# A change to a kernel

A Trainium2 kernel in Tile. Each change is traced through the code before it is run; then its result is given, and at the end why.

## The inputs

From the reference program:

~~~python
D_MODEL = 1024
BATCH = 1
SEQ = 2048
DEPTH = 1
CHUNK = 64
D_MIX = D_MODEL
D_SSM = D_MIX // 2
D_ATT = D_MIX - D_SSM
SSM_GROUP = 16
N_SSM_GROUPS = D_SSM // SSM_GROUP
SSM_STATE = 64
HEAD_DIM = 64
N_HEADS = D_ATT // HEAD_DIM
LEFT_CHUNKS = 8
BAND = (LEFT_CHUNKS + 1) * CHUNK
MAX_REL = 128
D_FF = -(-8 * D_MODEL // (3 * 256)) * 256
D_IN = D_SSM + 3 * D_ATT
EPS = 1e-6
DT_MIN = 1e-3
DT_MAX = 1e-1
kernel_name = "hymba_s5_chunked_attention_block"
_drawn_inputs = setup_inputs
def setup_inputs(seed: int = 0) -> dict:
    key = jax.random.key(seed)
    ks = jax.random.split(key, 24)
    f32 = jnp.float32
    L, G, P, H = DEPTH, N_SSM_GROUPS, SSM_STATE, SSM_GROUP
    def nrm(k, shape, scale):
        return jax.random.normal(k, shape, f32) * scale
    def gain(k, n):
        return 1.0 + 0.05 * jax.random.normal(k, (L, n), f32)
    lam_re = -0.5 + 0.01 * jax.random.normal(ks[3], (L, G, P), f32)
    lam_im = math.pi * jnp.arange(P, dtype=f32)[None, None, :] + 0.01 * jax.random.normal(ks[4], (L, G, P), f32)
    log_dt = jax.random.uniform(ks[5], (L, G), f32, math.log(DT_MIN), math.log(DT_MAX))
    return {
        "x": jax.random.normal(ks[0], (BATCH, SEQ, D_MODEL), f32),
        "norm_mix_g": gain(ks[1], D_MODEL),
        "w_in": nrm(ks[2], (L, D_MODEL, D_IN), D_MODEL ** -0.5),
        "ssm_lam_re": lam_re,
        "ssm_lam_im": lam_im,
        "ssm_log_dt": log_dt,
        "ssm_b_re": nrm(ks[6], (L, G, P, H), (2.0 * H) ** -0.5),
        "ssm_b_im": nrm(ks[7], (L, G, P, H), (2.0 * H) ** -0.5),
        "ssm_c_re": nrm(ks[8], (L, G, H, P), (2.0 * P) ** -0.5),
        "ssm_c_im": nrm(ks[9], (L, G, H, P), (2.0 * P) ** -0.5),
        "ssm_d": nrm(ks[10], (L, G, H), 1.0),
        "ssm_w_glu": nrm(ks[11], (L, D_SSM, D_SSM), D_SSM ** -0.5),
        "ssm_b_glu": nrm(ks[12], (L, D_SSM), 0.02),
        "attn_rel_bias": nrm(ks[13], (L, N_HEADS, 2 * MAX_REL + 1), 0.5),
        "norm_ssm_out_g": gain(ks[14], D_SSM),
        "norm_att_out_g": gain(ks[15], D_ATT),
        "w_out": nrm(ks[16], (L, D_MIX, D_MODEL), D_MIX ** -0.5),
        "norm_ffn_g": gain(ks[17], D_MODEL),
        "w_gate": nrm(ks[18], (L, D_MODEL, D_FF), D_MODEL ** -0.5),
        "w_up": nrm(ks[19], (L, D_MODEL, D_FF), D_MODEL ** -0.5),
        "w_down": nrm(ks[20], (L, D_FF, D_MODEL), D_FF ** -0.5),
        "norm_final_g": 1.0 + 0.05 * jax.random.normal(ks[21], (D_MODEL,), f32),
    }
def setup_inputs(seed=0):
    import zlib
    import numpy as np
    out = dict(_drawn_inputs(seed))
    spreads = {}
    factors = {'ssm_lam_re': 200.0,
     'ssm_b_glu': 8.0,
     'ssm_lam_im': 35.184,
     'ssm_log_dt': 40.232,
     'ssm_b_re': 49.168,
     'ssm_b_im': 49.328,
     'ssm_c_re': 49.432,
     'ssm_c_im': 49.312}
    for name, (base, spread) in spreads.items():
        noise = np.random.default_rng([zlib.crc32(name.encode()), seed]).standard_normal(out[name].shape)
        drawn = base * np.exp(spread * noise) if base else spread * noise
        out[name] = __import__('jax').numpy.asarray(drawn.astype(out[name].dtype))
    for name, factor in factors.items():
        out[name] = (out[name] * factor).astype(out[name].dtype)
    return out
~~~

## The kernel

This version passes the check below. Parts that the changes do not touch are left out, as marked.

~~~python
import math
from contextlib import ExitStack
from itertools import chain, cycle, islice
import concourse.bass as bass
import concourse.tile as tile
from concourse import mybir
from concourse.masks import make_identity
F32 = mybir.dt.float32
F32R = mybir.dt.float32r
I32 = mybir.dt.int32
AF = mybir.ActivationFunctionType
ALU = mybir.AluOpType
AX = mybir.AxisListType
P = 128
SEQ, D = 2048, 1024
KT = D // P
DS = 512
NG, CH, NS = 32, 16, 64
NPR = NG // 2
L = 8
NC = SEQ // L
GB, GP = 4, 2
H, HD = 8, 64
SB = 512
NSB = SEQ // SB
FF = 2816
NF = FF // P
HALF = 1024
EPS = 1e-6
LAG = 2
WB = 3
OPEN, GSTART = 119, 122
R1 = 13
SGB = 2
ON_POOL = 2, 5, 7
RA1, RA2 = 2, 12
QS = 4, 5, 6, 7, 0, 1, 2, 3
HTA = -12, -9
HTS = -8, -6
HTP = 2
LIGHT = 0.8
SL = 1
LPH = 2
V0 = 0, 4
DB, XB = 3, 2
SW = 15
CUT = -8, -2, 2, 7, 13, 19, 24
CUTL = -8, -2, 2, 7, 13, 19, 23
ORDER = "sptf"
PINA = True
YL = 8
YX = 9
X1B = 6
TAIL = (0, 512), (512, 256), (768, 256)
MAGIC = 12582912.0
F2 = NF // 2
SB_, CB_, GB_ = 5, 5, 10
DG = 3
DGROUPS = (3, 3, 3, 2), (3, 3, 3)
LATER = 230
TAILF = 9, 10, 20, 21
class Ordered:
    def __init__(self, tc):
        self.tc = tc
    def matmul(self, *a, **b):
        return self.tc.keep_in_program_order(self.tc.nc.tensor.matmul(*a, **b))
    def transpose(self, *a, **b):
        return self.tc.keep_in_program_order(self.tc.nc.tensor.transpose(*a, **b))
class Pinned:
    def __init__(self, tc, eng):
        self.tc, self.eng = tc, eng
    def __getattr__(self, name):
        f = getattr(self.eng, name)
        return lambda *a, **b: self.tc.keep_in_program_order(f(*a, **b))
class K:
    def __init__(self, tc, io):
        self.tc, self.nc, self.io = tc, tc.nc, io
        self.n = 0
        self.te = Ordered(tc)
        self.ta = self.te if PINA else tc.nc.tensor
        self.V, self.A, self.Q = (Pinned(tc, e) for e in (tc.nc.vector, tc.nc.scalar, tc.nc.sync))
    def pk(self):
        return self.tc.alloc_tile_pool(name="pk", bufs=1, side="right", reuse_waits="tile")
    def t(self, pool, tag, shape, dt=F32, **kw):
        self.n += 1
        return pool.tile(list(shape), dt, tag=tag, name=f"{tag}_{self.n}", **kw)
def f32(ap):
    return ap.bitcast(F32)
def newton(k, pool, ps, n, w, V=None):
    V = V or k.nc.vector
    v, f, y, o = (k.t(pool, t, [P, w], bufs=2) for t in ("nv", "nf", "ny", "no"))
    V.tensor_scalar(v[:], ps, 1.0 / n, EPS, op0=ALU.mult, op1=ALU.add)
    V.tensor_copy(f[:], v[:].bitcast(I32))
    V.tensor_scalar(f[:], f[:], -0.5, 1597463007.0, op0=ALU.mult, op1=ALU.add)
    V.tensor_copy(y[:].bitcast(I32), f[:])
    V.tensor_scalar(v[:], v[:], -0.5, None, op0=ALU.mult)
    for a, b in ((y, o), (o, y), (y, o)):
        V.tensor_tensor(f[:], a[:], a[:], op=ALU.mult)
        V.tensor_tensor(f[:], f[:], v[:], op=ALU.mult)
        V.scalar_tensor_tensor(b[:], f[:], 1.5, a[:], op0=ALU.add, op1=ALU.mult)
    return o
def tok_sums(k, te, ps, c, sq):
    for i in range(4):
        te.matmul(ps[:, c + i : c + i + 1], sq[:, i * P : (i + 1) * P], k.ones[:], start=True, stop=True)
def spread(k, te, pb, o, c):
    for i in range(4):
        te.transpose(pb[:, i * P : (i + 1) * P], o[:, c + i : c + i + 1].to_broadcast([P, P]), k.ident[:])
def rstd_steps(k, te, psum, pool, tag, sq, n, out, **kw):
    nt = out.shape[-1] // P
    ps = k.t(psum, *tag, **kw)
    sqs = sq if isinstance(sq, list) else [sq]
    for i in range(nt):
        for m, sq in enumerate(sqs):
            te.matmul(ps[:, i : i + 1], sq[:, i * P : (i + 1) * P], k.ones[:], start=m == 0, stop=m == len(sqs) - 1)
    with k.tc.high_priority():
        o = newton(k, pool, ps[:, :nt], n, nt)
    yield
    pb = k.t(psum, *tag, **kw)
    for i in range(nt):
        te.transpose(pb[:, i * P : (i + 1) * P], o[:, i : i + 1].to_broadcast([P, P]), k.ident[:])
    k.nc.scalar.copy(out, pb[:, : nt * P])
    yield
def mm3(te, out, whi, wlo, xhi, xlo, first, last, **kw):
    te.matmul(out, whi, xhi, start=first, stop=False, **kw)
    te.matmul(out, whi, xlo, start=False, stop=False, **kw)
    te.matmul(out, wlo, xhi, start=False, stop=last, **kw)
def split(k, hi, lo, raw, lo_eng=None, hi_eng=None):
    nc = k.nc
    (hi_eng or nc.scalar).copy(hi, raw)
    (lo_eng or nc.gpsimd).tensor_tensor(lo, raw, f32(hi), op=ALU.subtract)
def ssm_prologue(k, ident, S):
    tc, nc, io = k.tc, k.nc, k.io
    V = nc.vector
    with tc.tile_pool(name="pro", bufs=1) as p:
# ... lines 135 to 148 left out
        def sm(dt=F32):
            cnt[0] += 1
            return k.t(p, f"s{cnt[0]}", [P, NPR], dt)
        def ts(in0, s1, s2=None, op0=ALU.mult, op1=ALU.add):
            o = sm()
            if s2 is None:
                V.tensor_scalar(o[:], in0[:], s1, None, op0=op0)
            else:
                V.tensor_scalar(o[:], in0[:], s1, s2, op0=op0, op1=op1)
            return o
        def tt(a, b, op):
            o = sm()
            V.tensor_tensor(o[:], a[:], b[:], op=op)
            return o
        def stt(a, s, b, op0, op1):
            o = sm()
            V.scalar_tensor_tensor(o[:], a[:], s, b[:], op0=op0, op1=op1)
            return o
        def rnd(a, s):
            m = ts(a, s, MAGIC, ALU.mult, ALU.add)
            return ts(m, MAGIC, None, ALU.subtract)
        def poly(r, cs):
            o = ts(r, cs[0], cs[1])
            for c in cs[2:]:
                o = tt(o, r, ALU.mult)
                o = ts(o, c, None, ALU.add)
            return o
        def pow2(kk):
            f = ts(kk, 127.0, 8388608.0, ALU.add, ALU.mult)
            i = sm(I32)
            V.tensor_copy(i[:], f[:])
            return i
# ... lines 181 to 225 left out
        V.reciprocal(rden[:], den[:])
        a1 = ts(ar, 1.0, None, ALU.subtract)
        fr = tt(tt(tt(a1, lr, ALU.mult), tt(ai, li, ALU.mult), ALU.add), rden, ALU.mult)
        fi = tt(tt(tt(ai, lr, ALU.mult), tt(a1, li, ALU.mult), ALU.subtract), rden, ALU.mult)
        def cmul(our, oui, xr, xi, yr, yi, shape, neg=False, eng=V, tag="cm"):
            n = math.prod(shape)
            w = 576 if eng is V else 64
            ops = (ALU.add, ALU.subtract) if neg else (ALU.subtract, ALU.add)
            def v(m):
                a = k.t(p, tag + m, [P, w])[:, :n]
                if len(shape) == 3:
                    return a.rearrange("p (a b c) -> p a b c", a=shape[0], b=shape[1])
                return a.rearrange("p (a b) -> p a b", a=shape[0])
# ... lines 239 to 243 left out
        def transposes(pk, b_, wt):
            bst = k.t(pk, "bst", [P, 8, 2, NS], bufs=2)
            for q in range(4):
                ps = k.t(k.pro_psum, "pp", [P, 512])[:].rearrange("p (a b) -> p a b", a=4)
                for c in range(2):
                    k.te.transpose(ps[:, c, :], wt[c][:, q].rearrange("p j c -> p (j c)"), ident[:])
                nc.scalar.copy(bst[:, 2 * q : 2 * q + 2].rearrange("p g c n -> p c g n"), ps[:, :2].rearrange("p c (g n) -> p c g n", g=2))
                if q % 2:
                    yield
            nc.gpsimd.dma_start(S["bst"][b_], bst[:].rearrange("p g c n -> p (g c n)"))
        bbr, bbi = k.t(p, "bbr", [P, NPR, CH]), k.t(p, "bbi", [P, NPR, CH])
        def bc(a, n):
            return a.unsqueeze(2).to_broadcast([P, NPR, n])
# ... lines 257 to 261 left out
        V.tensor_copy(pi[:, :, 1:2], ai[:].unsqueeze(2))
        def extend(tr, ti, base, n, **kw):
            def b(a):
                return a[:, :, base : base + 1].to_broadcast([P, NPR, n])
            o = 1 if tr.shape[2] == 9 else 0
            cmul(tr[:, :, base + 1 : base + 1 + n], ti[:, :, base + 1 : base + 1 + n],
                 tr[:, :, o : o + n], ti[:, :, o : o + n], b(tr), b(ti), [NPR, n], **kw)
        extend(pr, pi, 1, 1)
        extend(pr, pi, 2, 2)
        extend(pr, pi, 4, 4)
        def pc(a, qs, n):
            return a[:, qs, :n].unsqueeze(3).to_broadcast([P, 4, n, CH])
        def rc(a, qs):
            return a[:, qs, L - 1 :: -1].unsqueeze(3).to_broadcast([P, 4, L, CH])
        def cc(a, qs, n):
            return a[:, qs].unsqueeze(2).to_broadcast([P, 4, n, CH])
# ... lines 278 to 280 left out
        yield
        def products(out, n, xr, xi, yr, yi, neg):
            ops = (ALU.add, ALU.subtract) if neg else (ALU.subtract, ALU.add)
            t1, t2 = (k.t(p, m, [P, 576])[:, : 64 * n].rearrange("p (a b c) -> p a b c", a=4, b=n) for m in ("cm1", "cm2"))
            for o, op, y1, y2 in ((out[0], ops[0], yr, yi), (out[1], ops[1], yi, yr)):
                k.V.tensor_tensor(t1, xr, y1, op=ALU.mult)
                yield
                k.V.tensor_tensor(t2, xi, y2, op=ALU.mult)
                yield
                k.V.tensor_tensor(o, t1, t2, op=op)
                yield
        def pair(n):
            ts = [k.t(p, f"vw{i}", [P, 576], bufs=4)[:, : 64 * n] for i in range(2)]
            return ts, [t.rearrange("p (a b c) -> p a b c", a=4, b=n) for t in ts]
        for b_ in range(4):
            qs = slice(4 * b_, 4 * b_ + 4)
            _, vt = pair(9)
            yield from products(vt, 9, pc(pr, qs, 9), pc(pi, qs, 9), cc(cr, qs, 9), cc(ci, qs, 9), True)
            for g2 in range(2):
                for c in range(2):
# ... lines 301 to 303 left out
        for b_ in range(4):
            qs = slice(4 * b_, 4 * b_ + 4)
            _, wt = pair(L)
            yield from products(wt, L, rc(pr, qs), rc(pi, qs), cc(bbr, qs, L), cc(bbi, qs, L), False)
            wts.append(wt)
        a8 = S["a8"]
        G, kw = nc.gpsimd, dict(eng=nc.gpsimd, tag="cp")
        G.tensor_copy(a8[:, 0, :, 0:1], pr[:, :, 8:9])
        G.tensor_copy(a8[:, 1, :, 0:1], pi[:, :, 8:9])
        for b_ in (0, 1, 3):
            extend(a8[:, 0], a8[:, 1], b_, b_ + 1, **kw)
        G.tensor_copy(a8[:, :, :, 8:9], a8[:, :, :, 7:8])
        for b_ in (0, 1, 3):
            extend(a8[:, 0, :, 8:], a8[:, 1, :, 8:], b_, b_ + 1, **kw)
        for n, e in enumerate((0, 7, 15)):
            G.tensor_scalar(S["sw"][:, n, 0, :], a8[:, 1, :, e], -1.0, None, op0=ALU.mult)
# ... lines 320 to 331 left out
        for b_ in range(4):
            vgs.append(k.t(pk, "vg", [P, 8, P], bufs=4))
            nc.sync.dma_start(vgs[b_][:], S["v"].rearrange("q g c n m -> (c n) (q g) m")[:, 8 * b_ : 8 * b_ + 8, :P])
        yield
# ... lines 336 to 350 left out
RING = "hi0x", "lo0x", "hi1x", "lo1x", "hi2x", "lo2x", "xt", "xt"
def u_phase(k, ident, S, aw, front):
    tc, nc, io = k.tc, k.nc, k.io
    with ExitStack() as cx:
        po = cx.enter_context(tc.tile_pool(name="uo", side="right", bufs=1, reuse_waits="tile"))
        p1 = cx.enter_context(tc.tile_pool(name="u1", side="right", bufs=1, reuse_waits="tile"))
        psum = cx.enter_context(tc.tile_pool(name="ups", bufs=6, space=bass.MemoryType.PSUM, reuse_waits="tile"))
        psum2 = cx.enter_context(tc.tile_pool(name="ups2", bufs=2, space=bass.MemoryType.PSUM, reuse_waits="tile"))
        k.pro_psum = psum2
        wh, wl = k.t(p1, "wuh", [P, KT, DS], F32R), k.t(p1, "wul", [P, KT, DS], F32R)
        rsn = S["rsn"][:].rearrange("p (c j) -> p j c", j=L)
        te, V, A, Q = k.te, k.V, k.A, k.Q
        X, ST, pbs = {}, {}, {}
        def ring(q):
            return k.t(aw, RING[q], [P, SB], bufs=2 if q > 5 else 1)
        def pair(b, q):
            pool, x = (po, "o") if b % 2 else (aw, "")
            return tuple(k.t(pool, f"{n}{q}{x}", [P, 512], F32R) for n in ("hi", "lo"))
        def load(b):
            xts = [ring(q) for q in range(KT)]
            for q, xt in enumerate(xts):
                Q.dma_start(xt[:], io["xp"][q * P : (q + 1) * P, 2 * b : 2 * b + 2, :].rearrange("p j c -> p (j c)"))
            return xts
        def operands(b, xts, work=0, each=None):
            X[b] = []
            for q, xt in enumerate(xts):
                hi, lo = pair(b, q)
                A.copy(hi[:], xt[:])
                V.tensor_tensor(lo[:], xt[:], f32(hi[:]), op=ALU.subtract)
                X[b].append((hi, lo))
                do(work)
                if each:
                    each(q)
# ... lines 384 to 399 left out
        def squares(b):
            ST[b] = ss = k.t(p1, "ss", [P, 4], bufs=4)
            for i in range(2):
                xn = k.t(aw, "w", [P, 2, D], bufs=WB)
                Q.dma_start(xn[:], io["x"].rearrange("(h p j) d -> j h p d", p=P, j=L)[2 * b + i].rearrange("h p d -> p h d"))
                for h in range(2):
                    A.activation(xn[:, h], xn[:, h], AF.Square, accum_out=ss[:, 2 * i + h : 2 * i + h + 1])
        def mm(b, f, ps, q):
            fs = slice(f * P, (f + 1) * P)
            mm3(te, ps[:], wh[:, q, fs], wl[:, q, fs], X[b][q][0][:], X[b][q][1][:], q == 0, q == KT - 1)
        def sums(b):
            ST[b] = newton(k, p1, ST[b][:], D, 4, V)
        def spread_(b):
            ps = k.t(psum2, "pp", [P, 512])
            spread(k, te, ps, ST[b], 0)
            pbs[b] = pb = k.t(p1, "pb", [P, 512], bufs=3)
            A.copy(pb[:], ps[:])
            A.copy(rsn[:, 2 * b : 2 * b + 2, :], pb[:].rearrange("p (j c) -> p j c", j=2))
        def evac(b, f, ps):
            us = k.t(p1, "us", [P, 2, NC], bufs=4)
            V.tensor_tensor(us[:], ps[:].rearrange("p (j c) -> p j c", j=2), pbs[b][:].rearrange("p (j c) -> p j c", j=2), op=ALU.mult)
            nc.gpsimd.dma_start(S["u"][f * P : (f + 1) * P, 2 * b : 2 * b + 2, :], us[:])
        def group(b, f, roots=None):
            ps = k.t(psum, "ps", [P, 512])
            for q in range(KT):
                if q == 4 and roots is not None:
                    spread_(roots)
                mm(b, f, ps, q)
            return ps
        def evacs(b, pss):
            for f in range(4):
                evac(b, f, pss[f])
        pss = [k.t(psum, "ps", [P, 512]) for _ in range(4)]
        pro = ssm_prologue(k, ident, S)
        def do(n):
            for _ in range(n):
                next(pro)
# ... lines 437 to 449 left out
        held = now + [group(1, 2), group(1, 3)]
# ... lines 451 to 458 left out
        held = now + [group(2, 2), group(2, 3, 2)]
# ... lines 460 to 468 left out
def ssm_unit(k, p, psum, S, b, eng):
    nc = k.nc
    F = GB * CH
    U = k.t(p, "U", [P, GB, NC])
    def load(out, in_):
        ins = nc.sync.dma_start(out, in_)
        if b == 0:
            k.tc.keep_in_program_order(ins)
# ... lines 477 to 488 left out
    X = k.t(p, "X", [P, 2, GP, NC])
    for q in range(GP):
        ps = k.t(psum, "pj", [P, 2, NC], bufs=2)
# ... lines 492 to 501 left out
    def step(dst, src, e, n):
        ar = a8[:, 0, qs, (0, 7, 15)[e]].unsqueeze(1).to_broadcast([P, 2, GP]).unsqueeze(3).to_broadcast([P, 2, GP, n])
        aw = S["sw"][:, e, :, qs].unsqueeze(3).to_broadcast([P, 2, GP, n])
        t = k.t(p, "st1", [P, 2, GP, NC // 8])
        t2 = k.t(p, "st2", [P, 2, GP, NC // 8])
        eng.tensor_tensor(t[:, :, :, :n], src, ar, op=ALU.mult)
        eng.tensor_tensor(t2[:, :, :, :n], src[:, ::-1], aw, op=ALU.mult)
        eng.tensor_tensor(dst, dst, t[:, :, :, :n], op=ALU.add)
        eng.tensor_tensor(dst, dst, t2[:, :, :, :n], op=ALU.add)
    def carry(dst, end, i0, n):
        for c in range(2):
            for e in range(2):
                t = k.t(p, "fx", [P, GP, NC // 8, 7])[:, :, :n]
                pw = a8[:, c if e == 0 else 1 - c, qs, i0 : i0 + 7].unsqueeze(2).to_broadcast([P, GP, n, 7])
                eng.tensor_tensor(t, end[:, e].unsqueeze(3).to_broadcast([P, GP, n, 7]), pw, op=ALU.mult)
                eng.tensor_tensor(dst[:, c], dst[:, c], t, op=ALU.subtract if e == 1 and c == 0 else ALU.add)
            yield
# ... lines 519 to 532 left out
    XG = k.XG
# ... lines 534 to 539 left out
    Y = k.t(p, "X", [P, GB, NC])
    for q in range(GP):
        ps = k.t(psum, "pj", [P, 2, NC], bufs=2)
# ... lines 543 to 551 left out
SSM_N = YL + GP + 7 + 7 + 3 + 4  + YX + GP
class Unit:
    def __init__(self, gen, n, s0, s1, pre=0, done=0, light=1):
        self.gen, self.n, self.s0, self.s1, self.pre, self.done = gen, n, s0, s1, pre, done
        self.room = lambda a, b: sum(light if s % 4 == LPH else 1 for s in range(a, b))
    def advance(self, s):
        if s < self.s0 - self.pre:
            return
        want = 1
        if s >= self.s0:
            want += math.ceil((self.n - 1) * self.room(self.s0, s + 1) / self.room(self.s0, self.s1) - 1e-9)
        if s >= self.s1 - 1:
            want = self.n + 1
        while self.done < want:
            self.done += 1
            if next(self.gen, self) is self:
                self.done = 1 << 30
def att_phase(k, ident, S):
    tc, nc, io = k.tc, k.nc, k.io
    with ExitStack() as cx:
        aw = tc.alloc_tile_pool(name="aw", reuse_waits="tile", bufs=1, side="right")
        hT, vts, qk, keep = {}, {}, {}, {}
        def load_w(sb, n):
            w = k.t(aw, "w", [P, 2, 1024], F32R, bufs=WB)
            if sb == 0:
                raw = k.t(aw, "raw", [P, 1024], bufs=2)
                pin = n in (0, 4)
                (k.Q if pin else nc.sync).dma_start(raw[:], io["w_qk"][n] if n < 8 else io["w_v"][n - 8])
                split(k, w[:, 0], w[:, 1], raw[:], k.V if pin else k.wlo_eng, k.A if pin else None)
                keep[n] = w
            else:
                nc.sync.dma_start(f32(w[:]), S["ws"][n])
            return w[:, 0], w[:, 1]
        def keep_w(n):
            if n in keep:
                (k.Q if n in (0, 4) else nc.sync).dma_start(S["ws"][n], f32(keep.pop(n)[:]))
        def hT_unit(sb, q0=0, q1=KT):
# ... lines 589 to 591 left out
            V, A, Q = (k.V, k.A, k.Q) if sb == 0 else (nc.vector, nc.scalar, nc.sync)
            def load(q):
                if q < q1:
                    x = RING[q] if sb == 0 and q < 2 * DB else None
                    xts[q] = k.t(aw, x, [P, SB]) if x else k.t(aw, "xt", [P, SB], bufs=XB)
                    Q.dma_start(xts[q][:], io["xt"][q * P : (q + 1) * P, ts])
# ... lines 598 to 600 left out
            def low(q):
                V.tensor_tensor(lo[q][:], xts[q][:], f32(hi[q][:]), op=ALU.subtract)
# ... lines 603 to 658 left out
        QK_N = 1 + 2 * KT
# ... lines 660 to 684 left out
        V_N = 1 + 4 * 4
# ... lines 686 to 688 left out
        def load_nb(h):
            nb = k.t(aa, "nb", [P, 640], bufs=2)
            nc.sync.dma_start(nb[:], S["nbm"][h])
            return nb
# ... lines 693 to 760 left out
        def pv_scale(st):
            sb, pr, _, _ = st
            ya, rb = yas[sb, pr], rbs.pop((sb, pr))
            pb = k.t(psum, "pj", [P, 512], bufs=2)
            for i in range(4):
                k.ta.transpose(pb[:, i * P : (i + 1) * P], rb[:, i].rearrange("p h d -> p (h d)"), ident[:])
            nc.vector.tensor_tensor(ya[:], ya[:], pb[:], op=ALU.mult)
            nc.sync.dma_start(S["ya"][sb, pr * P : (pr + 1) * P, :], ya[:])
        st_head, yas, sums, rbs = {}, {}, {}, {}
        steps = [(sb, pr, hh, qp) for sb in range(NSB) for pr in range(4) for hh in range(2) for qp in range(4)]
        first = qk_unit(0, 0)
        def table():
            corner = k.t(aw, "corner", [64, 64])
            nc.gpsimd.memset(corner[:], 1e30)
            k.Q.dma_start(S["nbm"][:], bass.AP(S["nb"].tensor, S["nb"].offset + 1, [[768, H], [1, P], [1, 640]]))
            for m in range(2):
                k.Q.dma_start(S["nbm"][:, m * 64 : m * 64 + 64, m * 576 : m * 576 + 64].rearrange("h p c -> p h c"), corner[:].unsqueeze(1).to_broadcast([64, H, 64]))
        def operands():
            for _ in hT_unit(0):
                pass
            table()
        pro = u_phase(k, ident, S, aw, (lambda: next(first), operands))
        pfs = cx.enter_context(tc.tile_pool(name="apf", bufs=2, space=bass.MemoryType.PSUM, reuse_waits="tile"))
        pps = k.pro_psum = tc.alloc_tile_pool(name="apro", bufs=6, space=bass.MemoryType.PSUM, reuse_waits="tile")
# ... lines 785 to 791 left out
        pv = cx.enter_context(tc.tile_pool(name="av", reuse_waits="tile", bufs=8))
        aa = cx.enter_context(tc.tile_pool(name="aa", reuse_waits="tile", bufs=1))
        sp = tc.alloc_tile_pool(name="ssm", reuse_waits="tile", bufs=1)
        psum = cx.enter_context(tc.tile_pool(name="aps", bufs=1, space=bass.MemoryType.PSUM, reuse_waits="tile"))
        psum2 = cx.enter_context(tc.tile_pool(name="aps2", bufs=1, space=bass.MemoryType.PSUM, reuse_waits="tile"))
        units = []
        for sb in range(NSB):
            g0 = sb * 32
            C = CUT if sb < NSB - 1 else CUTL
# ... lines 801 to 810 left out
        N = len(steps)
# ... lines 812 to 831 left out
PY, PZ = 8, 1
MIX_N = 17 + PY + PZ
def mix_phase(k, S, bank):
    tc, nc, io = k.tc, k.nc, k.io
    te = k.te
    with ExitStack() as cx:
        rx = ExitStack()
        my = rx.enter_context(tc.tile_pool(name="my", reuse_waits="tile", bufs=1, side="right"))
        mz = rx.enter_context(tc.tile_pool(name="mz", reuse_waits="tile", bufs=1, side="right"))
# ... lines 841 to 844 left out
        BIG = ("big", [P, 1024])
        W, Wg = {}, {}
        def load_wg():
            for q in range(4):
                wgh, wgl = Wg[q] = k.t(my, f"wgh{q}", [P, DS], F32R), k.t(my, f"wgl{q}", [P, DS], F32R)
                raw = k.t(mz, "sg", [P, DS], bufs=SGB)
                nc.sync.dma_start(raw[:], io["w_glu"][q * P : (q + 1) * P, :])
                split(k, wgh[:], wgl[:], raw[:], nc.vector)
        def load_wo(n, pool, tag, **kw):
            raw = k.t(pool, tag, [P, 1024], **kw)
            nc.sync.dma_start(raw[:], io["w_out"][QS[n] * P : (QS[n] + 1) * P, :])
            return raw
        def split_wo(raws):
            for n, q in enumerate(QS):
                W[q] = k.t(mx, f"woh{q}", [P, D], F32R), k.t(mx, f"wol{q}", [P, D], F32R)
                raw = raws[n] if n < len(raws) else load_wo(n, wr, "xt")
                split(k, W[q][0][:], W[q][1][:], raw[:], nc.vector if n % 2 else nc.gpsimd)
        def squares(src):
            sq = k.t(mz, "sq", [P, SB], bufs=2)
            for f in range(4):
                if f == 0:
                    nc.scalar.activation(sq[:], src[f], AF.Square)
                else:
                    t = k.t(mz, "sg", [P, SB], bufs=SGB)
                    nc.scalar.activation(t[:], src[f], AF.Square)
                    (nc.gpsimd if f == 2 else nc.vector).tensor_tensor(sq[:], sq[:], t[:], op=ALU.add)
            return sq
# ... lines 872 to 892 left out
        def load_a(b, sb):
            b.ya = [k.t(mw, f"ya{f}", [P, SB])[:] for f in range(4)]
            for f in range(4):
                nc.sync.dma_start(b.ya[f], S["ya"][sb, f * P : (f + 1) * P])
            b.sqa = squares(b.ya)
        def glu(b, bank, late=False):
            def by8(a):
                return a.rearrange("p (a b) -> p a b", a=L)
# ... lines 901 to 919 left out
        def rstd1(b, c, ps):
            tok_sums(k, te, ps, 0, b.sqs if c else b.sqa)
            with tc.high_priority():
                b.o[c] = newton(k, mz, ps[:, :4], DS, 4)
        def rstd2(b, c, pb):
            for f, (y, g) in enumerate(zip((b.ya, b.ys)[c], (ga, gs)[c : c + 1] * 4)):
                nc.vector.scalar_tensor_tensor(y, y, g[:, f : f + 1], pb, op0=ALU.mult, op1=ALU.mult)
        def big():
            return k.t(psum, *BIG)
        def norm(b, n):
            ps = big()
            pcs = [ps[:, 512 * c : 512 * c + 512] for c in range(2)]
            if n:
                for c in range(2):
                    spread(k, te, pcs[c], b.o[c], 0)
            for c in range(2):
                (rstd2 if n else rstd1)(b, c, pcs[c])
        def mixed(b, c):
            for n, (q, y) in enumerate(zip(QS[4 * c : 4 * c + 4], (b.ya, b.ys)[c])):
                mt = k.t(mx, f"m{q}", [P, 2, SB], F32R)
                mh, ml = b.m[q] = mt[:, 0], mt[:, 1]
                split(k, mh, ml, y, nc.gpsimd if n % 2 else nc.vector)
# ... lines 942 to 966 left out
        def next_block(sb):
            b = load(sb)
            load_a(b, sb)
            for _ in glu(b, big):
                pass
            return b
        def pre_tiles():
            while True:
                for f in range(4):
                    for m in "hl":
                        yield k.t(my, f"g{m}{f}", [P, SB])
                t = k.t(my, "yr", [P, 4, L, 128])[:].rearrange("p a b c -> p (a b c)")
                for i in range(8):
                    yield t[:, i * SB : (i + 1) * SB]
        load_wg()
        yield
        mw = rx.enter_context(tc.tile_pool(name="mw", reuse_waits="tile", bufs=2, side="right"))
        wr = rx.enter_context(tc.tile_pool(name="wr", reuse_waits="tile", bufs=2, side="right"))
# ... lines 985 to 1000 left out
        def bk():
            nonlocal psum
            psum = k.psum
            return bank() if psum is None else big()
# ... lines 1005 to 1008 left out
        psum, mx = k.psum, k.mx
# ... lines 1010 to 1015 left out
        for sb in range(NSB):
# ... lines 1017 to 1030 left out
            for n in range(4):
# ... lines 1032 to 1038 left out
                if n in (0, 1) and xr:
                    next(xr)
                if n in (1, 2) and sb + 1 < NSB:
                    norm(nxt, n - 1)
                for _ in range(PRE0.get((sb, n), 0)):
                    next(pre)
                if (sb, n) == (NSB - 1, 1):
                    rx.close()
                    k.ga1 = tc.alloc_tile_pool(name="ga1", reuse_waits="tile", bufs=1, side="right")
                    k.gr = tc.alloc_tile_pool(name="gr", reuse_waits="tile", bufs=2, side="right")
                    wr = cx.enter_context(tc.tile_pool(name="wr2", reuse_waits="tile", bufs=2, side="right"))
                    k.hT = build(k, S, 0, k.ga1, EARLY)
            if sb < NSB - 1:
                xr = rstd_steps(k, te, psum, k.mf, BIG, b.sa[:], D, S["rsn"][:, sb * SB : (sb + 1) * SB])
            if sb == 1:
                pre = pre_steps(k, S, 0, pre_tiles().__next__, True)
            k.last = b.sa[:]
            b = nxt
B11, B21, T2, T1, T3, B22, T4 = range(7)
EARLY, LATE = (B11, T1, T2, B21, T3), (B22, T4)
PRE0 = {(2, 1): 1, (2, 2): 1, (2, 3): 1, (3, 0): 2, (3, 1): 1}
def in_turn(n, load, first, second):
    for q in range(n + 1):
        if q:
            second(q - 1)
        if q < n:
            load(q)
            yield
            first(q)
        yield
def weight_steps(k, S, tile, tile1):
    nc = k.nc
    V = nc.vector
    st = {}
    def put(f, n, a):
        nc.sync.dma_start(S["wc"][f, n], a[:])
    def load(f):
        st[f] = []
        for r, c in ((0, 0), (0, 1), (F2, 0), (F2, 1)):
            a = tile()
            nc.sync.dma_start(a[:], k.io["w_down"][(f + r) * P : (f + r + 1) * P, c * 512 : (c + 1) * 512])
            st[f].append(a)
    def first(f):
        a11, a21, a12, a22 = st[f]
        for n, a in ((B11, a11), (B21, a12), (T4, a22)):
            put(f, n, a)
        s1 = tile1()
        V.tensor_tensor(s1[:], a21[:], a22[:], op=ALU.add)
        put(f, T1, s1)
        V.tensor_tensor(a21[:], a11[:], a21[:], op=ALU.subtract)
        put(f, T3, a21)
        st[f].append(s1)
    def second(f):
        a11, _, a12, _, s1 = st.pop(f)
        V.tensor_tensor(a11[:], s1[:], a11[:], op=ALU.subtract)
        put(f, T2, a11)
        V.tensor_tensor(a12[:], a12[:], a11[:], op=ALU.subtract)
        put(f, B22, a12)
    for m, f in enumerate(TAILF):
        k.Q.dma_start(S["wt"][m], k.io["w_down"][f * P : (f + 1) * P, :])
    yield from in_turn(F2, load, first, second)
def pre_steps(k, S, hf, tile, deep, tile1=None):
    nc = k.nc
    V = nc.vector
    t0 = hf * HALF
    st = {}
    def put(q, n, b):
        nc.sync.dma_start(S["hc"][hf, n, :, q], b)
    def load(q):
        st[q] = []
        for r, c in ((0, 0), (0, 1), (4, 0), (4, 1)):
            b = tile()[:]
            ts = slice(t0 + c * 512, t0 + c * 512 + 512)
            nc.sync.dma_start(b, S["x1"][(q + r) * P : (q + r + 1) * P, ts])
            st[q].append((b, q + r, ts))
    def first(q):
        for b, r, ts in st[q]:
            V.scalar_tensor_tensor(b, b, k.gf[:, r : r + 1], S["rsn"][:, ts], op0=ALU.mult, op1=ALU.mult)
        b11, b12, b21, b22 = st[q] = [b for b, _, _ in st[q]]
        for n, b in ((B11, b11), (B21, b21), (B22, b22)):
            put(q, n, b)
        t = (tile1 or tile)()[:]
        V.tensor_tensor(t, b12, b11, op=ALU.subtract)
        put(q, T1, t)
        V.tensor_tensor(b12, b22, b12, op=ALU.subtract)
        put(q, T3, b12)
        st[q].append(t)
    def second(q):
        b11, b12, b21, b22, t = st.pop(q)
        V.tensor_tensor(b22, b22, t, op=ALU.subtract)
        put(q, T2, b22)
        V.tensor_tensor(b21, b21, b22, op=ALU.subtract)
        put(q, T4, b21)
# ... lines 1132 to 1137 left out
    else:
        yield from in_turn(4, load, first, second)
def build(k, S, hf, pool, ns):
    hT = {}
    for n in ns:
        hi, lo = hT[n] = tuple(k.t(pool, f"{m}{n}", [P, 4, 512], F32R) for m in ("hi", "lo"))
        with k.tc.high_priority():
            for q in range(4) if hf == 0 else (slice(0, 4),):
                k.nc.sync.dma_start(f32(lo[:, q]), S["hc"][hf, n, :, q])
        for q in range(4):
            split(k, hi[:, q], lo[:, q], f32(lo[:, q]), k.nc.gpsimd if q % 2 else k.nc.vector)
    return hT
def gate_up_phase(k, S):
    tc, nc, io = k.tc, k.nc, k.io
    V, te = nc.vector, k.te
    with ExitStack() as cx:
        ga = cx.enter_context(tc.tile_pool(name="ga", reuse_waits="tile", bufs=1, side="right"))
        gp = cx.enter_context(tc.tile_pool(name="gp", reuse_waits="tile", bufs=4))
        g2 = cx.enter_context(tc.tile_pool(name="g2", reuse_waits="tile", bufs=2))
        gb = cx.enter_context(tc.tile_pool(name="gb", reuse_waits="tile", bufs=1))
        psum = {n: cx.enter_context(tc.tile_pool(name=f"gps{n}", bufs=b, space=bass.MemoryType.PSUM, reuse_waits="tile")) for n, b in (("W", 2), ("X", 3), ("Y", 3))}
        def bank(n):
            return k.t(psum[n], n, [P, 512])
        xr = rstd_steps(k, te, psum["X"], k.mf, ("X", [P, 512]), k.last, D, S["rsn"][:, (NSB - 1) * SB :])
        raws = cycle((k.gr,) * 2 + (g2,) * 2)
        class Proj:
# ... lines 1164 to 1169 left out
                def s(x, y, op):
                    o = k.t(gb, "S", [P, 512], bufs=SB_)
                    V.tensor_tensor(o[:], x, y, op=op)
                    return o[:]
# ... lines 1174 to 1177 left out
            def product(self, n, raw, ps, first):
                c = k.t(gb, "c", [P, 2, 512], F32R, bufs=CB_)
                split(k, c[:, 0], c[:, 1], raw)
                hi, lo = self.hT[n]
                for q in range(4):
                    cs = slice(q * P, (q + 1) * P)
                    mm3(te, ps[:], c[:, 0, cs], c[:, 1, cs], hi[:, q], lo[:, q], first and q == 0, q == 3, skip_group_check=True)
            def keep(self, ps):
                u = k.t(gb, "u", [P, 512], bufs=4)
                nc.scalar.copy(u[:], ps[:])
                return u
            def add(self, u, ps, r, c):
                V.tensor_tensor(u[:], u[:], ps[:], op=ALU.add)
                self.post(u, r, c)
            def one(self):
                self.x, self.y = bank("X"), bank("Y")
                self.product(B11, self.a11, self.x, True)
                self.u1 = self.keep(self.x)
                self.product(T1, self.s1, self.y, True)
            def two(self):
                w = bank("W")
                self.product(T2, self.s2, self.x, False)
                self.u2 = self.keep(self.x)
                self.product(B21, self.a12, w, True)
                self.add(self.u1, w, 0, 0)
                self.product(T3, self.s3, self.x, False)
                u3 = self.keep(self.x)
                self.add(u3, self.y, 1, 1)
            def three(self):
                self.product(B22, self.s4, self.y, False)
                self.add(self.u2, self.y, 0, 1)
                self.product(T4, self.a22, self.x, False)
                self.post(self.x, 1, 0)
        before = None
        tiles = (lambda: k.t(gp, "px", [P, 512])), (lambda: k.t(gb, "S", [P, 512], bufs=SB_))
        pre = chain(pre_steps(k, S, 1, tiles[0], False, tiles[1]), weight_steps(k, S, *tiles))
        for hf in range(2):
            hT = build(k, S, 1, k.ga1, EARLY) if hf else k.hT
            hT.update(build(k, S, hf, ga, LATE))
            for f in range(F2):
                gs = {}
                def gt():
                    return k.t(gb, "g", [P, 512], bufs=GB_)
                def gate(u, r, c, gs=gs):
                    g = gs[r, c] = gt()
                    nc.scalar.activation(g[:], u[:], AF.Silu)
                def up(u, r, c, gs=gs, hf=hf, f=f):
                    g = gs[r, c]
                    V.tensor_tensor(g[:], g[:], u[:], op=ALU.mult)
                    if hf and f + r * F2 in TAILF:
                        nc.sync.dma_start(S["h"][TAILF.index(f + r * F2), :, c * 512 : (c + 1) * 512], g[:])
                        return
                    def put(n, b):
                        nc.sync.dma_start(S["hq"][hf, f, n], b[:])
                    if (r, c) == (0, 0):
                        put(B11, g)
                    elif (r, c) == (1, 1):
                        put(B22, g)
                    elif (r, c) == (0, 1):
                        t1, t2 = gt(), gt()
                        V.tensor_tensor(t1[:], g[:], gs[0, 0][:], op=ALU.subtract)
                        put(T1, t1)
                        V.tensor_tensor(t2[:], gs[1, 1][:], t1[:], op=ALU.subtract)
                        put(T2, t2)
# ... lines 1242 to 1249 left out
                for w, post in (("w_gate", gate), ("w_up", up)):
# ... lines 1251 to 1255 left out
                    before = p
                    if hf or f > 1:
                        next(pre, None)
                if hf == 0 and f < 2:
                    next(xr)
        before.three()
    k.gr.release()
    k.ga1.release()
def down_phase(k, S):
    tc, nc, io = k.tc, k.nc, k.io
    V, te = nc.vector, k.te
    with ExitStack() as cx:
        fa = cx.enter_context(tc.tile_pool(name="fa", reuse_waits="tile", bufs=1))
        a0, r1, r2, a1 = (cx.enter_context(tc.tile_pool(name=n, reuse_waits="tile", bufs=b, side="right")) for n, b in (("a0", 1), ("r1", 4), ("r2", 6), ("a1", 1)))
        ring = cycle((r1,) * 4 + (r2,) * 6)
        dx, dy = (cx.enter_context(tc.tile_pool(name=n, bufs=4, space=bass.MemoryType.PSUM, reuse_waits="tile")) for n in ("dx", "dy"))
        def bank(pool):
            return k.t(pool, "ps", [P, 512])
        def operand(src, lo_eng, early=False):
            g, n = src.shape[0], src.shape[2]
            t = k.t(next(ring), "hd", [P, 2 * DG * 512], F32R)
            hi, lo = (t[:, m * g * n : (m + 1) * g * n].rearrange("p (g c) -> p g c", g=g) for m in range(2))
            with tc.high_priority() if early else ExitStack():
                nc.sync.dma_start(f32(lo), src.rearrange("g p c -> p g c"))
            split(k, hi, lo, f32(lo), lo_eng)
            return hi, lo
        def group(hf, f0, g, acc, early):
            fs = slice(f0, f0 + g)
            x, y = [bank(dx) for _ in range(4)], None
            for n, on_x, first, r, c in ((B11, 1, 1, 0, 0), (T1, 0, 1, 1, 1), (T2, 1, 0, 0, 1), (B22, 0, 0, 0, 1), (T3, 1, 0, 1, 1), (B21, 0, 1, 0, 0), (T4, 1, 0, 1, 0)):
                h = operand(S["hq"][hf, fs, n], V, early and n in (B11, T1))
                w = operand(S["wc"][fs, n], None, early and n in (B11, T1))
                if n == B11 and f0 == 0:
                    load_acc(hf, acc)
                if not on_x and first:
                    y = [bank(dy) for _ in range(4)]
                for i, ps in enumerate(x if on_x else y):
                    for f in range(g):
                        ic = slice(i * P, (i + 1) * P)
                        mm3(te, ps[:], w[0][:, f, ic], w[1][:, f, ic], h[0][:, f], h[1][:, f], first == 1 and f == 0, f == g - 1, skip_group_check=True)
                    a = acc[i + 4 * r][:, c * 512 : (c + 1) * 512]
                    V.tensor_tensor(a, a, ps[:], op=ALU.add)
        def load_acc(hf, acc):
            for i in range(KT):
                a = k.t((a0, a1)[hf], f"acc{i}", [P, HALF])
                nc.sync.dma_start(a[:], S["x1"][i * P : (i + 1) * P, hf * HALF : (hf + 1) * HALF])
                acc.append(a)
        def down(hs, ds, tiles, acc, t0, tn, end):
            pss = [bank(dy if tiles[0] else dx) for _ in tiles]
            ts = slice(t0, t0 + tn)
            for n, ((hh, hl), (dh, dl)) in enumerate(zip(hs, ds)):
                for i, ps in zip(tiles, pss):
                    ic = slice(i * P, (i + 1) * P)
                    mm3(te, ps[:, :tn], dh[:, 0, ic], dl[:, 0, ic], hh[:, 0, ts], hl[:, 0, ts], n == 0, n == len(hs) - 1)
            for i, ps in zip(tiles, pss):
                V.tensor_tensor(acc[i][:, ts], acc[i][:, ts], ps[:, :tn], op=ALU.add)
                end.square(i)
        class End:
            def __init__(self, hf, acc, t0, tn):
                self.acc, self.n, self.ts, self.out = acc, tn, slice(t0, t0 + tn), slice(hf * HALF + t0, hf * HALF + t0 + tn)
                self.sa = []
            def square(self, i):
                n, m = self.n, (i + 1) % 2 if self.n <= 256 and i > 1 else 0
                if i == 0 or i == 1 and n <= 256:
                    self.sa.append(k.t(fa, "sb", [P, 256]) if i else k.t(k.mf, "sa", [P, 512], bufs=2))
                    nc.scalar.activation(self.sa[i][:, :n], self.acc[i][:, self.ts], AF.Square)
                else:
                    t = k.t(fa, "sg", [P, 512], bufs=2)
                    nc.scalar.activation(t[:, :n], self.acc[i][:, self.ts], AF.Square)
                    (nc.gpsimd if m else nc.vector).tensor_tensor(self.sa[m][:, :n], self.sa[m][:, :n], t[:, :n], op=ALU.add)
            def sums(self):
                self.rs = k.t(fa, "rs", [P, 512])
                self.r = rstd_steps(k, k.te, dy, fa, ("ps", [P, 512]), self.sa, D, self.rs[:, : self.n])
                next(self.r)
                for i in ON_POOL:
                    v = self.acc[i][:, self.ts]
                    nc.scalar.activation(v, v, AF.Copy, scale=k.go[:, i : i + 1])
            def products(self):
                next(self.r)
                for i, a in enumerate(self.acc):
                    v = a[:, self.ts]
                    if i in ON_POOL:
                        nc.gpsimd.tensor_tensor(v, v, self.rs[:, : self.n], op=ALU.mult)
                    else:
                        nc.vector.scalar_tensor_tensor(v, v, k.go[:, i : i + 1], self.rs[:, : self.n], op0=ALU.mult, op1=ALU.mult)
                    nc.sync.dma_start(io["out"][i * P : (i + 1) * P, self.out], a[:, self.ts])
        ends = []
        for hf in range(2):
            acc = []
            f0 = 0
            for n, g in enumerate(DGROUPS[hf]):
                group(hf, f0, g, acc, (hf, n) == (0, 0))
                f0 += g
                if n in (0, 1):
                    for e in ends:
                        (e.sums, e.products)[n]()
            if hf == 0:
                ends = [End(hf, acc, t, 512) for t in (0, 512)]
                for e in ends:
                    for i in range(KT):
                        e.square(i)
        hs, ds = zip(*((operand(S["h"][m : m + 1], V), operand(S["wt"][m : m + 1], None)) for m in range(4)))
        last = None
        for t0, tn in TAIL:
            if t0 == 512:
                last.sums()
            e = End(1, acc, t0, tn)
            for i in (0, 4):
                down(hs, ds, range(i, i + 4), acc, t0, tn, e)
                if t0 > 512 and i == 0:
                    last.sums()
                if t0 > 512 and i == 4 or t0 == 512 and i == 0:
                    last.products()
            last = e
        last.sums()
        last.products()
def block_kernel(tc, io, phases="pusamf"):
    nc = tc.nc
    k = K(tc, io)
    k.ssm_eng, k.wlo_eng = nc.gpsimd, nc.vector
    with ExitStack() as cx:
        dram = cx.enter_context(tc.tile_pool(name="dram", bufs=1, space=bass.MemoryType.DRAM))
        cp = cx.enter_context(tc.tile_pool(name="const", bufs=1))
        k.t(cx.enter_context(tc.tile_pool(name="edge", bufs=1, side="right")), "edge", [P, 56])
        def pp():
            return tc.tile_pool(name="psum", bufs=4, space=bass.MemoryType.PSUM, reuse_waits="tile")
        S = {
            "u": k.t(dram, "u", [DS, L, NC]), "y": k.t(dram, "y", [DS, L, NC]),
            "ya": k.t(dram, "ya_s", [NSB, DS, SB]), "x1": k.t(dram, "x1", [D, SEQ]),
            "k": k.t(dram, "ks", [2, H, P, SB]), "nbm": k.t(dram, "nbms", [H, P, 640]), "nb": k.t(dram, "nbs", [H, 768]),
            "bst": k.t(dram, "bsts", [4, P, 8 * P]), "v": k.t(dram, "vs", [NPR, 2, 2, NS, 9 * CH]),
            "hc": k.t(dram, "hc", [2, 7, P, 4, 512]), "h": k.t(dram, "hs", [4, P, HALF]), "ws": k.t(dram, "wss", [12, P, 2, 1024]),
            "hq": k.t(dram, "hq", [2, F2, 7, P, 512]), "wc": k.t(dram, "wc", [F2, 7, P, 512]), "wt": k.t(dram, "wt", [4, P, HALF]),
            "bb": k.t(dram, "bbs", [NPR, 2, 2, NS, CH]), "kt": k.t(dram, "kts", [CH, NG, 2, P]),
        }
        k.psum = None
        k.names = {n: a.tensor.name for n, a in S.items()}
        ident = k.t(cp, "ident", [P, P])
# ... lines 1394 to 1396 left out
        nc.vector.memset(k.ones[:], 1.0)
        k.gm, k.gf, k.go = (k.t(cp, n, [P, KT]) for n in ("g_mix", "g_ffn", "g_final"))
        for n, g in (("g_mix", k.gm), ("g_ffn", k.gf), ("g_final", k.go)):
            nc.sync.dma_start(g[:], io[n])
        S["rsn"] = k.t(cp, "rsn", [P, SEQ])
        with tc.tile_pool(name="nbp", bufs=1) as p:
# ... lines 1403 to 1406 left out
        with tc.tile_pool(name="powers", bufs=1) as p:
# ... lines 1408 to 1410 left out
        with tc.tile_pool(name="mf", reuse_waits="tile", bufs=1) as mf:
            with pp() as psum, tc.tile_pool(name="mx", reuse_waits="tile", bufs=1) as mx:
                k.psum, k.mf, k.mx = psum, mf, mx
                for _ in mix:
                    pass
# ... lines 1416 to 1421 left out
    def pairs(v):
        return np.ascontiguousarray(v.reshape(NPR, 2, NS, -1).transpose(1, 2, 0, 3).reshape(P, NPR, -1))
    def cols(v):
        return np.ascontiguousarray(v.reshape(-1, P).T)
    def blocks(v, r, c):
        v = v.reshape(v.shape[0] // r, r // P, P, -1, c).transpose(0, 3, 2, 1, 4)
        return v.reshape(-1, P, r // P * c)
# ... lines 1429 to 1442 left out
def kernel(**inputs):
# ... lines 1444 to 1448 left out
    for name, a in layout(inputs).items():
        arrays[f"in_{name}"] = a
        io[name] = nc.dram_tensor(f"in_{name}", a.shape, mybir.dt.from_np(a.dtype), kind="ExternalInput").ap()
    io["out"] = nc.dram_tensor("out", (D, SEQ), F32, kind="ExternalOutput").ap()
# ... lines 1453 to 1457 left out
~~~

## The check

Each version is built for the chip and then run in the instruction-level simulator with its race detector on. The run must end, and the outputs must be finite and agree with the reference within bounds. A version can fail by a data race, a semaphore race, a deadlock, NaN or inf, wrong values, a read of memory that it has not written, or a refusal by the build. The simulator fills memory that was never written with NaN and refuses most reads of bytes that still belong to an earlier tile. Tile gives a tile its slot at its first write; tiles of one tag take their slots in the order in which the code first writes them, while other ready work may be reordered; a deadlock over slots is found when the kernel is built.

## Change 1, to the kernel above

~~~diff
--- before.py
+++ after.py
@@ -1282,11 +1282,13 @@
         def group(hf, f0, g, acc, early):
             fs = slice(f0, f0 + g)
             x, y = [bank(dx) for _ in range(4)], None
+            loaded = []
             for n, on_x, first, r, c in ((B11, 1, 1, 0, 0), (T1, 0, 1, 1, 1), (T2, 1, 0, 0, 1), (B22, 0, 0, 0, 1), (T3, 1, 0, 1, 1), (B21, 0, 1, 0, 0), (T4, 1, 0, 1, 0)):
                 h = operand(S["hq"][hf, fs, n], V, early and n in (B11, T1))
-                w = operand(S["wc"][fs, n], None, early and n in (B11, T1))
-                if n == B11 and f0 == 0:
-                    load_acc(hf, acc)
+                w = operand(S["wc"][fs, n], V if early else None, early and n in (B11, T1))
+                if f0 == 0 and n != B22 and (r, c) not in loaded:
+                    loaded.append((r, c))
+                    load_acc(hf, acc, r, c)
                 if not on_x and first:
                     y = [bank(dy) for _ in range(4)]
                 for i, ps in enumerate(x if on_x else y):
@@ -1295,15 +1297,17 @@
                         mm3(te, ps[:], w[0][:, f, ic], w[1][:, f, ic], h[0][:, f], h[1][:, f], first == 1 and f == 0, f == g - 1, skip_group_check=True)
                     a = acc[i + 4 * r][:, c * 512 : (c + 1) * 512]
                     V.tensor_tensor(a, a, ps[:], op=ALU.add)
-        def load_acc(hf, acc):
-            for i in range(KT):
-                a = k.t((a0, a1)[hf], f"acc{i}", [P, HALF])
-                nc.sync.dma_start(a[:], S["x1"][i * P : (i + 1) * P, hf * HALF : (hf + 1) * HALF])
-                acc.append(a)
-        def down(hs, ds, tiles, acc, t0, tn, end):
+        def load_acc(hf, acc, r, c):
+            if not acc:
+                acc += [k.t((a0, a1)[hf], f"acc{i}", [P, HALF]) for i in range(KT)]
+            for i in range(4 * r, 4 * r + 4):
+                nc.sync.dma_start(acc[i][:, c * 512 : (c + 1) * 512], S["x1"][i * P : (i + 1) * P, hf * HALF + c * 512 : hf * HALF + (c + 1) * 512])
+        def down(hs, ds, tiles, acc, t0, tn, end, mid=None):
             pss = [bank(dy if tiles[0] else dx) for _ in tiles]
             ts = slice(t0, t0 + tn)
             for n, ((hh, hl), (dh, dl)) in enumerate(zip(hs, ds)):
+                if n == 2 and mid:
+                    mid()
                 for i, ps in zip(tiles, pss):
                     ic = slice(i * P, (i + 1) * P)
                     mm3(te, ps[:, :tn], dh[:, 0, ic], dl[:, 0, ic], hh[:, 0, ts], hl[:, 0, ts], n == 0, n == len(hs) - 1)
@@ -1357,15 +1361,11 @@
         hs, ds = zip(*((operand(S["h"][m : m + 1], V), operand(S["wt"][m : m + 1], None)) for m in range(4)))
         last = None
         for t0, tn in TAIL:
-            if t0 == 512:
-                last.sums()
             e = End(1, acc, t0, tn)
             for i in (0, 4):
-                down(hs, ds, range(i, i + 4), acc, t0, tn, e)
-                if t0 > 512 and i == 0:
+                down(hs, ds, range(i, i + 4), acc, t0, tn, e, last and i and last.products)
+                if last and i == 0:
                     last.sums()
-                if t0 > 512 and i == 4 or t0 == 512 and i == 0:
-                    last.products()
             last = e
         last.sums()
         last.products()
~~~

### Trace

1. The diff, hunk by hunk.
 - `group`: a list `loaded` is added. The `w` operand's low half goes to `V` when `early` is true. `load_acc` is now called per quadrant `(r, c)` when `f0 == 0`.
 - `load_acc(hf, acc, r, c)`: makes the eight `acc{i}` tiles (pool `a0` or `a1`) once, then four DMAs of [128, 512] from `S["x1"]` instead of eight of [128, 1024].
 - `down`: a parameter `mid`, called when `n == 2`, between TensorE matmuls. PSUM pools `dx` and `dy`, tag `ps`.
 - The `TAIL` loop: at t0 = 512 `last.sums()` moves behind the first `down`; `last.products` becomes the `mid` of the second.

2. Is every quadrant of `acc` written before its add reads it? The first group of a half runs its tuples in this order: B11 (0,0) loads; T1 (1,1) loads; T2 (0,1) loads; B22 (0,1) is skipped by `n != B22` and was loaded by T2; T3 (1,1) was loaded; B21 (0,0) was loaded; T4 (1,0) loads. Each `load_acc` stands above the `V.tensor_tensor(a, a, ps[:], op=ALU.add)` of its own tuple, and `a = acc[i + 4 * r][:, c * 512 : (c + 1) * 512]` is exactly the loaded range. All four quadrants are in by T4. Groups with `f0` of 3, 6 or 9 find a full `acc`.

3. Do indices and slots of the quarter loads hold? For hf = 1, r = 1, c = 1 the rows are i = 4..7 and the columns of `x1` are 1024 + 512 to 2048, which ends at SEQ. `acc += [...]` extends the caller's list in place, so `End` and `down` see the eight tiles. Each tag `acc0`..`acc7` holds one tile per pool, so no slot within a pool is contested. `End.square` reads whole rows only after all groups, when all columns have been written.

4. Can the later quarter load hold up the operand ring? `ring` is four of `r1`, then six of `r2`. T4's operands are numbers 12 and 13 and take the slots of T1's operands (2 and 3), freed by T1's split and matmuls. Those need T1's DMAs, which come before. The T4 quarter of `acc` waits for nothing that T4 itself produces. The second `y` set at B21 needs the adds of T1 and B22, whose quadrants (1,1) and (0,1) are loaded by then. No cycle arises.

5. Is the new engine for `w` legal? `split(..., lo_eng)` writes `lo = raw - hi` with `raw` the same bytes as `lo`, in SBUF, all starting at partition 0. `operand(S["hq"]...)` already sends the same shape to `V`; the two inputs start in one quadrant, so the Trainium skill's hang condition for two SBUF inputs in different quadrants is not met. This closes.

6. What does `mid` evaluate to? `last and i and last.products`: for t0 = 0, `last` is None, so no call. For t0 = 512, i = 0 gives 0, no call; i = 4 gives the bound method. The same holds for t0 = 768. `hs` has four entries (`for m in range(4)`), so `n == 2` is reached in each `down`.

7. Is the generator in `End` stepped correctly? `sums` makes `self.r` and runs to the first `yield`; `products` runs to the second. For t0 = 512: `down` i = 0, `sums` of the t0 = 0 block, then `products` inside `down` i = 4. All eight `square` calls of the t0 = 0 block were made before. The call order is sound; the banks remain to be counted.

8. Banks in the t0 = 512 block. `dx` and `dy` have `bufs=4` each, and `bank` makes [P, 512] fp32, 2048 bytes, one bank. That is 8 banks, all that the Trainium skill gives a partition.
 - `down` with tiles 0..3: `dy if tiles[0] else dx` gives `dx`; four banks, closed by n = 3 and read by the adds.
 - `last.sums()`: `rstd_steps(k, k.te, dy, fa, ("ps", [P, 512]), ...)` takes one `dy` bank for the sums. `newton` reads it and it is then free. The earlier `dy` tiles (t0 = 0, tiles 4..7) are freed by their adds.
 - `down` with tiles 4..7: `tiles[0]` is 4, so `dy`. At n = 0 the matmuls write all four tiles of `pss`; all four `dy` slots are now held.
 - n = 1 accumulates in the same four.
 - n = 2: `mid()` is `last.products`, whose `next(self.r)` does `pb = k.t(psum, *tag, **kw)` with psum = `dy`, tag `ps`: a fifth live tile of four slots.

9. Can one of the four be released before `pb` is first written? Each `ps` of `pss` is still written by matmuls n = 2 and n = 3 and then read by `V.tensor_tensor(acc[i][:, ts], acc[i][:, ts], ps[:, :tn], op=ALU.add)`. Those come after `mid()` in the code. A release depends on all accessors, the add included.

10. Could the scheduler issue the n = 2 and n = 3 matmuls ahead of the transposes? Both go through `Ordered`: `mm3` is called with `te = k.te`, and `rstd_steps` received `k.te`, and each wraps its instruction in `keep_in_program_order`. The first transpose of `pb` therefore stands in front of those matmuls on TensorE. The transpose waits for a `dy` slot, the slot for an add, the add for the n = 3 matmul, and that matmul for the transpose. The cycle is closed.

11. Did the old order have it? Before the change `products` ran after `down` of tiles 0..3 at t0 = 512, with only `dx` in use, or after a whole `down` at t0 = 768, when the `dy` adds were already in the code. At neither place were four `dy` tiles open across the transposes, so the old count fits. In hf = 1, `e.products` is still called after `group`, when its `y` adds have all been issued; that place is unchanged.

12. Remaining places: the final `last.sums()` and `last.products()` follow complete `down` calls and find `dy` free. At t0 = 768 the same cycle as in step 8 would recur.

13. Weighing: the quarter loads, the `V` split and the generator order hold. The fifth `dy` tile inside an open four-bank accumulation fails on every schedule that keeps TensorE's program order, and slot cycles are found when the kernel is built. The forecast is a deadlock over the `dy` slots at the `products` call inside `down`, t0 = 512, tiles 4..7.

Verdict before the run: it deadlocks (chance of passing: 3 in 100).

### Result

The version deadlocked.

~~~text
DeadlockException: Deadlock detected!
Tile ps_3598_20106 (needed by I-20107, InstMatmult from kernel.py::68) is waiting for a slot of tag 'ps' of pool 'dy' (bufs=4); all of that tag's slots are held by ps_3594_20078, ps_3595_20079, ps_3596_20080, ps_3597_20081.
If the tiles on a line above must be live at the same time, raise bufs= for their tag or give some of them another tag.
  line 1453, in kernel: with tile.TileContext(nc) as tc:
~~~

## Trying a fix

Steps 8 to 10 found this. `ps_3594` to `ps_3597` are the four open `dy` banks of `down`; `ps_3598`, wanted by I-20107, is `pb`, written from `mid()`. The repair must give `pb` a bank outside that open set; `dx` has its reads already in the code.

~~~diff
--- before.py
+++ after.py
@@ -1330,5 +1330,5 @@
             def sums(self):
                 self.rs = k.t(fa, "rs", [P, 512])
-                self.r = rstd_steps(k, k.te, dy, fa, ("ps", [P, 512]), self.sa, D, self.rs[:, : self.n])
+                self.r = rstd_steps(k, k.te, dx, fa, ("ps", [P, 512]), self.sa, D, self.rs[:, : self.n])
                 next(self.r)
                 for i in ON_POOL:
~~~

When `mid()` runs, tiles 0..3 have closed and their adds, like `newton`'s read, need no later TensorE work, so `pb` gets a `dx` slot. The next `down` waits only for its copy. In hf = 1 both calls follow complete groups, whose `dx` adds are in the code. PSUM stays at eight banks. The single `sb` slot is also safe: the old sums do not wait for the new square. A fault in the quarter loads hidden by the build failure remains the main risk. Chance of passing: 89 in 100.

The patched version passed the check.

The run confirms that the moved `products` call builds and passes once `pb` lies in `dx`; it was not run on a chip. The patch cures the fault and keeps the change whole. It also moves the `sums` bank, which now waits for a `dx` add. "The next `down` waits only for its copy" is false: its four `dx` banks also wait for earlier adds and `newton`'s read. The same line serves `t0 = 768`.

## Why change 1 failed

One slot per live tile: a tile that is first written inside an open accumulation needs a slot whose release does not wait for matmuls that `Ordered` keeps behind that write. The rule comes from the message and the code's `bufs=4`. Before the change, `products` ran only between complete `down` or `group` calls, when the matmuls and adds that free a `dy` bank already stood ahead of the transposes.

On a chip. The build stops while the instructions are being ordered, so no program exists and nothing reaches a chip.

The trace in hindsight. Steps 8 to 10 decided it, and they hold. Step 3 says that `End.square` reads whole rows, but it reads only the columns `self.ts`; its conclusion is not changed by that. The deadlock did not test the doubts closed in steps 2 to 7 at run time; the patched version keeps those lines, apart from the bank that `sums` and `products` take, and it passed. The recurrence at `t0 = 768` in step 12 was not seen separately, since the build stopped at one deadlock and the message names no block. No deciding step rested on left-out lines.

To carry over. When a step that takes a new PSUM tile is moved into the middle of an open accumulation, count the tiles of that pool and tag still awaiting their last read. If they fill `bufs` and program order puts the new tile's first write ahead of the matmuls that finish them, the slots deadlock.
